# A change to a kernel

A Trainium2 kernel in raw Bass. Each change is traced through the code before it is run; then its result is given, and at the end why.

## The inputs

From the reference program:

~~~python
D_MODEL = 2048
BATCH = 1
SEQ = 256
DEPTH = 1
HEAD_DIM = 128
GRID_W = 64
Q_BLOCK = 128
A_Q_HEADS = 8
A_KV_HEADS = 2
A_GROUP = A_Q_HEADS // A_KV_HEADS
B_HEADS = 8
WIN_ROWS_MAX = 8
WIN_COLS = 16
A_WIDTH = A_Q_HEADS * HEAD_DIM
B_WIDTH = B_HEADS * HEAD_DIM
MIX_WIDTH = A_WIDTH + B_WIDTH
A_KV_WIDTH = A_KV_HEADS * HEAD_DIM
IN_WIDTH = A_WIDTH + 2 * A_KV_WIDTH + 3 * B_WIDTH
D_FF = 4 * D_MODEL
PLE_DIM = 256
ROPE_THETA = 10000.0
ROPE_AXIS_DIM = HEAD_DIM // 2
NORM_EPS = 1e-6
CTX_LEN = 256
D_CONV = D_MODEL // 2
CONV_WIDTH = 31
CONV_PAD = (CONV_WIDTH - 1) // 2
D_HGRN = D_MODEL // 2
HGRN_HEAD_DIM = 128
HGRN_HEADS = D_HGRN // HGRN_HEAD_DIM
HGRN_CHUNK = 64
D_FF_2 = 4 * D_MODEL
N_MOD = 6
EPS = 1e-6
D_IN = 5 * D_HGRN + 2 * D_CONV + 2 * D_MODEL
_drawn_inputs = setup_inputs
def setup_inputs(seed=0):
    out = dict(first_inputs(seed))
    for name, value in second_inputs(seed + 1).items():
        if name != "x":
            out[name + "_2"] = value
    return out
def setup_inputs(seed=0):
    import zlib
    import numpy as np
    out = dict(_drawn_inputs(seed))
    spreads = {}
    factors = {'q_norm': 3.73,
     'k_norm': 3.203,
     'pre_ple_norm': 5.635,
     'ctx_2': 8.0,
     'c_ctx_2': 8.0,
     'b_mod_2': 3.637,
     'norm_pre_mix_2': 5.952,
     'norm_post_mix_2': 7.9,
     'norm_pre_mlp_2': 6.643,
     'norm_post_mlp_2': 7.849,
     'conv_dw_b_2': 64.0,
     'conv_ln_g_2': 64.0,
     'conv_ln_b_2': 200.0,
     'hgrn_lb_logits_2': 8.0,
     'hgrn_norm_g_2': 8.0}
    for name, (base, spread) in spreads.items():
        noise = np.random.default_rng([zlib.crc32(name.encode()), seed]).standard_normal(out[name].shape)
        drawn = base * np.exp(spread * noise) if base else spread * noise
        out[name] = __import__('jax').numpy.asarray(drawn.astype(out[name].dtype))
    for name, factor in factors.items():
        out[name] = (out[name] * factor).astype(out[name].dtype)
    return out
~~~

## The kernel

This version passes the check below. Parts that the changes do not touch are left out, as marked.

~~~python
from contextlib import ExitStack
import numpy as np
import concourse.bass as bass
from concourse import mybir
ALU = mybir.AluOpType
ACT = mybir.ActivationFunctionType
F32 = mybir.dt.float32
F32R = mybir.dt.float32r
I8 = mybir.dt.int8
AX_X = mybir.AxisListType.X
P = 128
T = 256
TH = T // P
D = 2048
KT = D // P
NCH = 512
HD = 128
GRID = 64
ROWS = T // GRID
A_Q, A_KV, B_H = 8, 2, 8
IN1 = (A_Q + 2 * A_KV + 3 * B_H) * HD
DFF = 4 * D
PLE = 256
RPB_R, RPB_C = 15, 31
WIN = 16
EPS = 1e-6
SCALE = float(HD) ** -0.5
DH = 1024
HH = DH // HD
TAPS = 31
NSLOT = 4
# ... lines 32 to 34 left out
VEC_GROUPS = [
    [("pre_mix_norm", 16)],
    [("pre_mlp_norm", 16), ("pre_ple_norm", 16), ("norm_pre_mix_2", 16),
     ("norm_pre_mlp_2", 16), ("norm_post_mix_2", 16), ("norm_post_mlp_2", 16)],
    [("c_2", 64), ("c_ctx_2", 64)],
    [("conv_dw_w_2a", 128)],
# ... lines 41 to 44 left out
COL = {}
# ... lines 46 to 50 left out
NCOL = _n
NCOL_MB = NCOL - 128
LB0 = COL["hgrn_lb_logits_2"]
STACK = 4
ROWS_OF = P // STACK
# ... lines 56 to 62 left out
ROOTS = ["norm0", "post0", "norm1", "normc", "post1", "norm2", "post2", "norm3", "post3", "norm4", "post4"]
RMS = {k: n for n, k in enumerate(ROOTS)}
# ... lines 65 to 80 left out
    ident = np.eye(P, dtype=np.float32)
# ... lines 82 to 98 left out
        for th in range(TH):
# ... lines 100 to 110 left out
def build(nc, I, out):
    ctx = ExitStack()
    with ctx:
# ... lines 114 to 116 left out
        def at(name, shape, dt, offset):
            size = int(np.prod(shape[1:])) * (1 if dt == I8 else 4)
            assert offset + size <= limit, (name, offset + size, limit)
            return nc.alloc_sbuf_tensor_at(name, shape, dt, offset=offset)
# ... lines 121 to 125 left out
        def sem(name):
            return ctx.enter_context(nc.semaphore(name))
        K = 1024
        raw = sb("raw", [P, NSLOT, 2, NCH], F32)
        whi_at = cursor[0]
        whi = sb("whi", [P, NSLOT, 2, NCH], F32R)
        wlo_at = cursor[0]
        wlo = sb("wlo", [P, NSLOT, 2, NCH], F32R)
        xhi_at = cursor[0]
# ... lines 135 to 142 left out
        res = sb("res", [P, TH, D], F32)
        small = sb("small", [P, 2 * P], F32)
        ident = small[:, 0:P]
        ones = small[:, P:2 * P]
        cols = sb("cols", [P, NCOL], F32)
        mcol = sb("mcol", [P, 5, KT], F32)
# ... lines 149 to 156 left out
        stat = sb("stat", [P, 128], F32)
        ngain_at = cursor[0]
        ngain = sb("ngain", [P, NCH], F32)
        c_part = at("c_part", [P, 128], F32, ngain_at)
# ... lines 161 to 165 left out
        yrow = at("yrow", [P, TH, D], F32, work_at)
        gbc = at("gbc", [P, D], F32, work_at + 32 * K)
        rrow = at("rrow", [P, TH, NCH], F32, work_at + 32 * K)
        sqrow = at("sqrow", [P, TH, NCH], F32, work_at + 36 * K)
        erow = at("erow", [P, TH, D], F32, work_at + 16 * K)
        trow = at("trow", [P, TH, D], F32, work_at + 16 * K)
        tjunk = at("tjunk", [P, D], F32, work_at + 32 * K)
# ... lines 173 to 178 stand in the diff
        yjunk = at("yjunk", [P, TH, NCH], F32, xlo_at)
        djunk = at("djunk", [P, TH, NCH], F32, xlo_at + 4 * K)
        x2junk = at("x2junk", [P, D], F32, xlo_at + 8 * K)
# ... lines 182 to 185 left out
        vecs = at("vecs", [P, len(VEC_GROUPS), P], F32, work_at + 52 * K)
# ... lines 187 to 195 left out
        bias_rows = nc.dram_tensor("bias_rows", (GRID, NB), F32, kind="Internal").ap()
# ... lines 197 to 200 left out
        PB = [prob[:, 0], prob[:, 1], prob2[:]]
# ... lines 202 to 208 left out
        lb = at("lb", [P, 2, DH], F32, work_at + 48 * K)
        mask_rows = at("mask_rows", [P, len(LEVELS) + 1, P], F32, xhi_at)
        rows5 = at("rows5", [P, 5, TH, DH], F32, work_at)
        RV, RF, RQ, RG = 0, 1, 3, 4
# ... lines 213 to 235 left out
        def tap_part(x, ct, dd, of_input):
            a, b = max(0, -dd), max(0, dd)
            off = dd if of_input else 0
            if ct < HH // 2:
# ... lines 240 to 245 stand in the diff
        SSTEPS = ["diag"] + LEVELS + ["cross"]
        N_E, N_S = len(ESTEPS), len(SSTEPS)
# ... lines 248 to 254 left out
        ps = ctx.enter_context(nc.psum_tensor("ps", [P, 8, NCH], F32))
# ... lines 256 to 258 left out
        hi_done = sem("hi_done")
        lo_done = sem("lo_done")
        pe_done = sem("pe_done")
        acc_free = sem("acc_free")
# ... lines 263 to 271 left out
        vec_in = sem("vec_in")
        vec_turned = sem("vec_turned")
        vec_cols = sem("vec_cols")
        c_exp = sem("c_exp")
        mod_out = sem("mod_out")
# ... lines 277 to 279 left out
        m_mul = sem("m_mul")
# ... lines 281 to 302 left out
        out_done = sem("out_done")
        ss_done = sem("ss_done")
        ms_done = sem("ms_done")
        rstd_done = sem("rstd_done")
        mcol_done = sem("mcol_done")
        lb_diff = sem("lb_diff")
# ... lines 309 to 315 stand in the diff
        ctx_f = sem("ctx_f")
# ... lines 317 to 331 left out
        kt_done = sem("kt_done")
# ... lines 333 to 342 left out
        oc_done = sem("oc_done")
# ... lines 344 to 346 left out
        on_done = sem("on_done")
# ... lines 348 to 371 left out
        gb_done = sem("gb_done")
        gb_out = sem("gb_out")
        S = {}
# ... lines 375 to 378 left out
            S["res", k] = sem(f"res_{k}")
# ... lines 380 to 382 left out
        for k in ("post0", "post2", "norm3", "post3", "norm4", "post4"):
            S["sq", k] = sem(f"sq_{k}")
# ... lines 385 to 390 stand in the diff
            return w.rearrange("(q k p) n -> p q k n", p=P, k=2)
        w_in, w_o, w_up, w_down = (pieces(I[n][0]) for n in ("w_in", "w_o", "w_up", "w_down"))
        w_gate, w_ple = (pieces(I[n][0]) for n in ("w_ple_gate", "w_ple_proj"))
        SEQ = [("U", c) for c in range(4)] + [("D", c) for c in range(4)]
        SS, SQ = 52, 120
# ... lines 396 to 401 left out
        NSB = DFF // D
        plan = {}
# ... lines 404 to 423 left out
        n_pieces = pc[0]
        MODQ, MOD_AT, SUM_AT, RED_AT = [], {}, {}, {}
        UNITS, UNIT_END = [], []
# ... lines 427 to 456 left out
        def merge(*extras):
            out = {}
            for e in extras:
                for u, f in e.items():
                    out.setdefault(u, []).append(f)
            return {u: (lambda fs=fs: [f() for f in fs]) for u, fs in out.items()}
        def bank(g):
            return 2 * (g % 2)
# ... lines 465 to 467 left out
        def place(table):
            out = {}
            for a, f in table.items():
                out.setdefault(a // 8, {})[a % 8] = f
            return out
# ... lines 473 to 476 left out
        def rows_of(x):
            return x.rearrange("(h p) n -> p h n", p=P)
# ... lines 479 to 488 left out
        def _(sp):
# ... lines 490 to 492 left out
            def vector_loads(first, last):
                for gi, group in list(enumerate(VEC_GROUPS))[first:last]:
                    r = 0
                    for name, rows in group if gi else ():
                        dst = vecs[r:r + rows, gi, :]
                        if name == "conv_dw_w_2a":
                            src = I["conv_dw_w_2"][0].rearrange("a (b p) -> (a b) p", p=P)[0:128]
                        elif name == "conv_dw_w_2b":
                            src = I["conv_dw_w_2"][0].rearrange("a (b p) -> (a b) p", p=P)[128:248]
# ... lines 502 to 509 stand in the diff
                        r += rows
            def bias_rows_out():
                sp.dma_start(bias_rows, bass.AP(I["rel_pos_bias"].tensor, 0, [[0, GRID], [1, NB]])).then_inc(bias_copied, 16)
# ... lines 513 to 521 left out
            def chunk(w, p, col, n=8, s=0, extra=()):
                for u in range(n):
                    load(w[:, u, :, bass.ds(col, NCH)], p + u, s + u)
                    if u in extra:
                        extra[u]()
# ... lines 527 to 547 left out
            def mod_load(q):
                n, r, _, _, _ = MODQ[q]
                if q == n_mlp1_mods:
                    sp.wait_ge(o2_done, NPAIR)
                if q >= MSLOT:
                    done = MODQ[q - MSLOT]
                    sp.wait_ge(m_mul, done[4] + 2 * done[3])
                else:
# ... lines 556 to 562 stand in the diff
            for c in range(4):
                chunk(w_ple, plan["ple"][0] + c, c * NCH, n=1, s=c)
            def mlp(k, up, down):
                for i in range(NSB):
                    for j, (kind, c) in enumerate(SEQ):
                        p = plan[k][0] + 8 * (len(SEQ) * i + j)
                        extra = mod_extra(k, len(SEQ) * i + j, mod_load)
                        if kind == "U":
                            chunk(up, p, i * D + c * NCH, extra=extra)
                        else:
                            for u in range(8):
                                load(down[:, i * 8 + u, :, c * NCH:(c + 1) * NCH], p + u, u)
                                if u in extra:
                                    extra[u]()
# ... lines 577 to 592 left out
                chunk(w_ho, plan["ho"][0] + 4 * c, c * NCH, n=4, extra=mix_slots(MOD_AT, 16 + 4 * c, 4, mod_load))
# ... lines 594 to 604 stand in the diff
                if isinstance(p, int) and p >= n_pieces:
                    return
                act.wait_ge(landed[s % NSLOT], (p - s % NSLOT) * 4 + 16)
                if not (isinstance(p, int) and p < NSLOT):
                    act.wait_ge(pe_done, p - (NSLOT - 1))
                nc.scalar.activation(whi[:, s % NSLOT], raw[:, s % NSLOT], ACT.Copy).then_inc(hi_done, 1)
            def chunk(p, evac=None, n=8, s=0, extra=(), held=0):
                for u in range(n):
                    if u in extra:
                        extra[u]()
                    if u < n - held:
                        split(p + (3 + u), s + 3 + u)
                if evac:
                    act.wait_ge(pe_done, p + n)
                    evac()
# ... lines 620 to 637 left out
            def x_high(g):
                t0 = TG["norm0"][0]
                act.wait_ge(t_done, t0 + g + 1)
                for j in range(2):
                    kt = 2 * g + j
                    ins = nc.scalar.activation(xhi[:, kt], ps[:, TB[(t0 + g) % 2], j * T:(j + 1) * T], ACT.Copy, scale=gain0[:, kt:kt + 1])
                ins.then_inc(t_hi, 1)
            def x_square():
# ... lines 646 to 657 stand in the diff
                    ins = nc.scalar.activation(gqk[:, a * HD:b * HD].rearrange("p (h d) -> p h d", d=HD),
                                               g2[:, n].unsqueeze(1).to_broadcast([P, b - a, HD]), ACT.Copy)
# ... lines 660 to 674 left out
            x_high(2)
            split(2, 2)
# ... lines 677 to 683 stand in the diff
            def turn_out(g):
# ... lines 685 to 687 left out
            def softmax_exp(i):
# ... lines 689 to 691 left out
                for th in range(TH):
                    src = PB[i % 3][:, th] if i < B_H else ps[:, i % 2, th * T:(th + 1) * T]
# ... lines 694 to 781 left out
            def mod_high(k, g, dst, gain, shift):
# ... lines 783 to 788 left out
                for j in range(2):
                    kt = 2 * g + j
# ... lines 791 to 794 left out
                nc.scalar.activation(dst[:, 2 * g:2 * g + 2], tcol[:, g % 2], ACT.Copy).then_inc(t_hi, 1)
            c_first = len(SEQ) * (NSB - 1) * 8
            d_first = c_first + 32
            mlp("mlp1", 0, True, place({1: high1(3), 2: high1(4), 3: high1(5), 4: high1(6), 5: high1(7), 6: norm1_square,
                                        8: embedding_out, c_first: context_in,
# ... lines 800 to 810 stand in the diff
            def sums_load():
                act.wait_ge(m_turned, n_mlp1_units)
                act.dma_start(sums[:].rearrange("p a b -> p (a b)"), I["k_sums"]).then_inc(sums_in, 16)
            def post1_gain():
                act.wait_ge(pe_done, plan["ctx"][0])
# ... lines 816 to 831 left out
            def state_out(d):
                for n in (2 * d, 2 * d + 1):
                    act.wait_ge(st_done, 2 * d + 2)
                    nc.scalar.activation(S0[:, d, n % 2 * NCH:(n % 2 + 1) * NCH], ps[:, 6 + n % 2], ACT.Copy).then_inc(st_out, 1)
            gain2 = col("pre_ple_norm")
            def norm2_high(g):
                if g == 0:
# ... lines 839 to 845 stand in the diff
            for c in range(5):
# ... lines 847 to 1041 left out
            def out_scaled(pair):
                act.wait_ge(on_rstd, pair + 1)
                for j in range(4):
                    c = (2 * pair + j % 2) * HD
                    ins = nc.scalar.activation(rows5[:, RQ, j // 2, c:c + HD], ps[:, 6, j * HD:(j + 1) * HD], ACT.Copy,
                                               scale=stat[:, 44 + j:45 + j])
                ins.then_inc(oc_done, 1)
# ... lines 1049 to 1083 left out
            def o2_high(g):
                t0 = TG["o2"][0]
                act.wait_ge(t_done, t0 + g + 1)
                nc.scalar.activation(hhi[:, HH + 2 * g:HH + 2 * g + 2], ps[:, TB[(t0 + g) % 2]].rearrange("p (a b) -> p a b", a=2),
                                     ACT.Copy).then_inc(t_hi, 1)
            def y_high(g):
                t0 = TG["y"][0]
                act.wait_ge(t_done, t0 + g + 1)
                if g == 4:
                    act.wait_ge(pe_done, plan["wo2"][0])
                nc.scalar.activation(hhi[:, 2 * g:2 * g + 2], ps[:, TB[(t0 + g) % 2]].rearrange("p (a b) -> p a b", a=2), ACT.Copy)\
                    .then_inc(t_hi, 1)
# ... lines 1096 to 1107 stand in the diff
# ... lines 1108 to 1144 left out
            def post4_squares(c):
                act.wait_ge(acc_free, plan["mlp2"][1] + len(SEQ) * NSB - 4 + c + 3)
                if c:
                    act.wait_ge(S["sq", "post4"], c)
                for th in range(TH):
                    ins = nc.scalar.activation(ojunk[:, th], yrow[:, th, c * NCH:(c + 1) * NCH], ACT.Square,
                                               accum_out=stat[:, SS + 4 * th + c:SS + 4 * th + c + 1])
                ins.then_inc(S["sq", "post4"], 1)
            last = 8 * (len(SEQ) * NSB - 4)
# ... lines 1154 to 1162 stand in the diff
                if t >= 2:
# ... lines 1164 to 1170 left out
            def chunk(p, g, hi, lo, n=8, s=0, par=None, inserts=None, tokens=None):
                par = g if par is None else par
                pe.wait_ge(acc_free, g + 1)
                for u in range(n):
# ... lines 1175 to 1177 left out
                    def products(m, a, b):
                        for th in range(TH):
                            for k in range(2):
                                kt = 2 * u + k
                                ins = nc.tensor.matmul(ps[:, bank(par) + th], a[:, kt, th * P:(th + 1) * P],
                                                       b[:, (s + u) % NSLOT, k], start=(kt == 0 and m == 0),
                                                       stop=(kt == 2 * n - 1 and m == 2))
                        return ins
                    if high_ready:
                        high_ready()
                    pe.wait_ge(hi_done, p + (u + 1))
                    products(0, hi, whi)
                    if low_ready:
                        low_ready()
# ... lines 1192 to 1203 stand in the diff
                pe.wait_ge(x_in[max(n for n, (a, b) in enumerate(X_PARTS) if a <= 2 * g * P)], 16)
                turn(TG["norm0"][0] + g, [(j * T + th * P, res[:, th, (2 * g + j) * P:(2 * g + j + 1) * P])
# ... lines 1206 to 1285 left out
            def heads_of(u):
                n = 1 + max(HEAD_KT.index(2 * u), HEAD_KT.index(2 * u + 1))
                return (lambda: pe.wait_ge(o_hi, n)), (lambda: pe.wait_ge(o_lo, n))
# ... lines 1289 to 1295 stand in the diff
                    pe.wait_ge(m_red, q)
# ... lines 1297 to 1320 left out
            def mlp(k, u0, extras, first):
                p0, g0 = plan[k]
                t0 = TG[k][0]
                for i in range(NSB):
                    for j, (kind, c) in enumerate(SEQ):
# ... lines 1326 to 1335 left out
                        def hidden(u, i=i):
# ... lines 1337 to 1342 stand in the diff
                for f in sum_inserts(k, len(SEQ) * NSB).values():
# ... lines 1344 to 1351 left out
            def turn2(g):
                pe.wait_ge(S["res", "post1"], g // 2 + 1)
                norm_turn("norm2", g, res)
# ... lines 1355 to 1369 left out
            def context_state(n):
                d = n // 2
                pe.wait_ge(cs_dec, n + 1)
# ... lines 1373 to 1397 stand in the diff
                      tokens={} if c else {u: (high_of("normc", u), lambda u=u: pe.wait_ge(x_lo, u + 1)) for u in range(8)})
# ... lines 1399 to 1577 left out
            def o2_turn(g):
                pe.wait_ge(on_done, g + 1)
                turn_pair(TG["o2"][0] + g, rows5[:, RQ], 2 * g)
# ... lines 1581 to 1599 stand in the diff
            p0, g0 = plan["ho"]
# ... lines 1601 to 1621 left out
            def mlp2_rest(u):
# ... lines 1623 to 1629 stand in the diff
            steps = [0]
            def step(ins):
                steps[0] += 1
                ins.then_inc(dve_step, 1)
                dve.wait_ge(dve_step, steps[0])
# ... lines 1635 to 1640 left out
            def chunk(p, evac=None, n=8, s=0, extra=(), held=0):
                for u in range(n):
                    if u in extra:
                        extra[u]()
                    if u < n - held:
                        split(p + (3 + u), s + 3 + u)
                if evac:
                    dve.wait_ge(pe_done, p + n)
                    evac()
# ... lines 1650 to 1686 left out
            def lb_softmax():
                dve.wait_ge(lb_exp, 1)
                step(nc.vector.tensor_tensor(l1, l0, l1, ALU.add))
                step(nc.vector.reciprocal(l1, l1))
# ... lines 1691 to 1697 stand in the diff
                nc.vector.tensor_tensor(cc, ce, cc, ALU.mult).then_inc(silu_done, 1)
            assert n0 == 0
            dve.wait_ge(vec_turned, 1)
            nc.vector.tensor_copy(cols[:, 0:KT], ps[:, MB, 0:KT]).then_inc(vec_cols, 1)
# ... lines 1702 to 1787 left out
            mps = ps[:, MB, 0:2 * NMOD * KT].rearrange("p (a b) -> p a b", b=2)
            def mod_total(q):
# ... lines 1790 to 1796 stand in the diff
            def mod_product(q):
# ... lines 1798 to 1801 left out
                for h in range(2):
                    kt = 2 * r + h
# ... lines 1804 to 1812 left out
            def chunk_mean_square(k, at):
                dve.wait_ge(S["sq", k], 4)
                step(nc.vector.tensor_reduce(stat[:, 0:2], stat[:, at:at + 8].rearrange("p (h c) -> p h c", c=4), AX_X, ALU.add))
                nc.vector.tensor_scalar(stat[:, 4:6], stat[:, 0:2], 1.0 / D, EPS, ALU.mult, ALU.add).then_inc(ms_done, 1)
            def psum_gain(k, c, g):
                if c == 3:
                    chunk_mean_square(k, SS)
                dve.wait_ge(S["sq", k], c + 1)
# ... lines 1821 to 1827 stand in the diff
            def post_res(k, row, c):
                dve.wait_ge(rstd_done, RMS[k] + 1)
                cs = slice(c * NCH, (c + 1) * NCH)
                for th in range(TH):
                    ins = nc.vector.scalar_tensor_tensor(out=res[:, th, cs], in0=row[:, th, cs], scalar=stat[:, 8 + th:9 + th],
                                                         in1=res[:, th, cs], op0=ALU.mult, op1=ALU.add)
                ins.then_inc(S["res", k], 1)
# ... lines 1835 to 1856 left out
            def mlp(k, extras):
                p0, g0 = plan[k]
                t0, h0 = TG[k]
                for i in range(NSB):
                    for j, (kind, c) in enumerate(SEQ):
                        n = len(SEQ) * i + j
                        def turned(c=SEQ[j - 1][1], i=i):
                            for h in range(2):
                                dve.wait_ge(t_hi, i * 8 + (h0 + 2 * c + h + 1))
                                kt = 4 * c + 2 * h
                                nc.vector.tensor_tensor(hlo[:, kt:kt + 2], ps[:, TB[(t0 + h) % 2]].rearrange("p (a b) -> p a b", a=2),
                                                        hhi[:, kt:kt + 2].bitcast(F32), ALU.subtract).then_inc(t_free, 1)
                        def down(c=c, g=g0 + n):
                            for th in range(TH):
# ... lines 1871 to 1877 stand in the diff
            bmod = col("b_mod_2", NMOD * KT)
            def mod_of_mixer():
                dve.wait_ge(m_red, n_ctx_units)
                nc.vector.tensor_tensor(modT[:, 0:NX], mps[:, 0:NX, 0], bmod[:, 0:NX], ALU.add)
                nc.vector.tensor_tensor(modT1[:], mps[:, 0:NX, 1], bmod[:, 0:NX], ALU.add).then_inc(mod_out, 1)
# ... lines 1883 to 1923 left out
            def forget(f, d, c, ready, done):
                l = lb[:, d, c:c + NCH].unsqueeze(1).to_broadcast([P, TH, NCH])
                def add_one():
# ... lines 1927 to 1933 stand in the diff
            def ctx_forget(c):
                return forget(cf[:, c // 2 - 1, :, c % 2 * NCH:(c % 2 + 1) * NCH], c // 2 - 1, c % 2 * NCH, ctx_group(c) + 3, ctx_f)
            def post1_chunk(c):
                dve.wait_ge(rstd_done, RMS["post1"] + 1)
                dve.wait_ge(S["gain", "post1"], 16)
                cs = slice(c * NCH, (c + 1) * NCH)
# ... lines 1940 to 1943 left out
                nc.vector.tensor_tensor(res[:, :, cs], res[:, :, cs], yrow[:, :, cs], ALU.add).then_inc(S["res", "post1"], 1)
# ... lines 1945 to 2154 left out
            def row_mean_square():
                dve.wait_ge(S["sq", "norm4"], TH)
                nc.vector.tensor_scalar(stat[:, X2 + 2:X2 + 4], stat[:, X2:X2 + 2], 1.0 / D, None, ALU.mult).then_inc(dve_step, 1)
                steps[0] += 1
            def post3_gain(c):
# ... lines 2160 to 2166 stand in the diff
                b = bank(g0 + c)
                if c < 3:
                    nc.vector.tensor_tensor(yrow[:, :, cs], ps[:, b:b + 2], gbc[:, cs].unsqueeze(1).to_broadcast([P, TH, NCH]),
                                            ALU.mult).then_inc(acc_free, 1)
# ... lines 2171 to 2207 left out
            def last_mods():
                dve.wait_ge(m_red, len(UNITS))
                step(nc.vector.tensor_tensor(modT[:, NM:], mps[:, NM:, 0], bmod[:, NM:], ALU.add))
# ... lines 2211 to 2228 stand in the diff
            nc.gpsimd.memset(half, -0.5).then_inc(half_set, 1)
            for n in range(2):
                nc.gpsimd.memset(stat[:, 82 + n:83 + n], 0.0).then_inc(acc_free, 1)
                nc.gpsimd.memset(stat[:, 86 + n:87 + n], 0.0).then_inc(sq_done, 1)
            def rstd(k):
                pool.wait_ge(ms_done, RMS[k] + 1)
                nc.gpsimd.tensor_tensor(stat[:, 8:10], stat[:, 4:6], stat[:, 64:66], ALU.pow).then_inc(rstd_done, 1)
# ... lines 2236 to 2243 left out
            def mlp(i, k):
                g0 = plan[k][1]
                for j in range(len(SEQ)):
                    if j and SEQ[j - 1][0] == "U":
                        c = SEQ[j - 1][1]
                        for th in range(TH):
                            pool.wait_ge(acc_free, i * len(SEQ) + (g0 + j + 2))
                            pool.wait_ge(t_done, i * 8 + (TG[k][0] + 2 * c))
                            nc.gpsimd.tensor_tensor(sqrow[:, th], rrow[:, th], rrow[:, th], ALU.mult).then_inc(sq_done, 1)
# ... lines 2253 to 2295 left out
            pool.wait_ge(ms_done, RMS["norm4"] + 1)
            nc.gpsimd.tensor_tensor(stat[:, 10:12], stat[:, 4:6], stat[:, 64:66], ALU.pow).then_inc(rstd_done, 1)
            with pool.Fori(0, NSB) as i:
# ... lines 2299 to 2305 stand in the diff
          "w_in_2", "conv_dw_w_2", "conv_dw_b_2", "conv_ln_g_2", "conv_ln_b_2", "conv_pw_w_2", "hgrn_lb_logits_2",
          "hgrn_norm_g_2", "hgrn_out_w_2", "w_out_2", "mlp_w1_2", "mlp_w2_2"]
def kernel(**inputs):
# ... lines 2309 to 2313 left out
    I = {name: nc.dram_tensor(name, a.shape, mybir.dt.from_np(a.dtype), kind="ExternalInput").ap()
# ... lines 2315 to 2319 left out
~~~

## The check

Each version is built for the chip and then run in the instruction-level simulator with its race detector on. The run must end, and the outputs must be finite and agree with the reference within bounds. A version can fail by a data race, a semaphore race, a deadlock, NaN or inf, wrong values, a read of memory that it has not written, or a refusal by the build. The simulator fills memory that was never written with NaN and refuses most reads of bytes that still belong to an earlier tile.

## Change 1, to the kernel above

~~~diff
--- before.py
+++ after.py
@@ -173,6 +173,7 @@
         cjunk = at("cjunk", [P, D], F32, hhi_at)
         gbc1 = at("gbc1", [P, D], F32, hlo_at)
         gbc2 = at("gbc2", [P, D], F32, work_at)
+        y3row = at("y3row", [P, TH, NCH], F32, xhi_at)
         gbc4 = at("gbc4", [P, D], F32, work_at + 16 * K)
         ojunk = at("ojunk", [P, TH, NCH], F32, work_at + 24 * K)
         sig = at("sig", [P, TH, NCH], F32, tcol_at)
@@ -240,6 +241,7 @@
                 return x.rearrange("p (r c) -> p r c", c=GRID)[:, :, a + off:GRID - b + off]
             return x[:, (a + off) * GRID:T + (off - b) * GRID]
         scratch = nc.dram_tensor("x_mid", (P, TH, D), F32, kind="Internal").ap()
+        row_scratch = nc.dram_tensor("row_columns", (3, D), F32, kind="Internal").ap()
         e_scratch = nc.dram_tensor("e_mid", (P, TH, D), F32, kind="Internal").ap()
         NPAIR = HH // 2
         ESTEPS = [("level", u, h) for u in range(4) for h in range(2)] + [("init", 0, 0)]
@@ -309,7 +311,7 @@
         lb_exp = sem("lb_exp")
         e_out = sem("e_out")
         e_in = sem("e_in")
-        lb_turned = sem("lb_turned")
+        lb_out = sem("lb_out")
         lb_rows = sem("lb_rows")
         lb_soft = sem("lb_soft")
         ctx_in = sem("ctx_in")
@@ -385,6 +387,9 @@
         S["y", "post2"] = sem("y_post2")
         y2_sum = sem("y2_sum")
         yx_sum = sem("yx_sum")
+        half_done = sem("half_done")
+        last_sum = sem("last_sum")
+        last_sq = sem("last_sq")
         S["yg", "post2"] = sem("yg_post2")
         S["yg", "post4"] = sem("yg_post4")
         def pieces(w):
@@ -502,8 +507,8 @@
                         elif name == "hgrn_lb_logits_2":
                             src = bass.AP(I[name].tensor, 0, [[P, 32], [1, P]])
                         elif name in ("c_2", "c_ctx_2"):
-                            src = bass.AP(I[name].tensor, 0, [[ROWS_OF, rows], [0, STACK], [1, ROWS_OF]])
-                            dst = dst.rearrange("r (a b) -> r a b", a=STACK)
+                            src = I[name].rearrange("(b p) -> b p", p=ROWS_OF) if name == "c_ctx_2" else I[name][0].rearrange("(b p) -> b p", p=ROWS_OF)
+                            dst = vecs[r:r + rows, gi, 0:ROWS_OF]
                         else:
                             src = I[name][0].rearrange("(b p) -> b p", p=P)
                         sp.dma_start(dst, src).then_inc(vec_in, 16)
@@ -556,7 +561,7 @@
                     sp.wait_ge(o_lo, NHEAD)
                 width = NMOD * D
                 for h in range(2):
-                    src = bass.AP(I["w_mod_2"].tensor, ROWS_OF * (2 * r + h) * width + n * D, [[NCH, STACK], [width, ROWS_OF], [1, NCH]])
+                    src = bass.AP(I["w_mod_2"].tensor, ROWS_OF * (2 * r + h) * width + n * D, [[width, ROWS_OF], [NCH, STACK], [1, NCH]])
                     sp.dma_start(mraw[:, q % MSLOT, h], src).then_inc(m_landed[q % MSLOT], 16)
             for c in range(4):
                 chunk(w_o, plan["o"][0] + 8 * c, c * NCH, extra=mod_extra("o", c, mod_load))
@@ -594,11 +599,12 @@
             for c in range(4):
                 chunk(w_wo2, plan["wo2"][0] + 8 * c, c * NCH, extra=mix_slots(MOD_AT, 32 + 8 * c, 8, mod_load))
             mlp("mlp2", w_up2, w_down2)
-            for c in range(4):
-                cs = slice(c * NCH, (c + 1) * NCH)
-                sp.wait_ge(S["res", "post4"], c + 1)
-                sp.dma_start(rows_of(out[0])[:, :, cs], res[:, :, cs]).then_inc(out_done, 16)
-            sp.wait_ge(out_done, 64)
+            for th in range(TH):
+                for c in range(4):
+                    cs = slice(c * NCH, (c + 1) * NCH)
+                    sp.wait_ge(S["res", "post4"], 4 * th + c + 1)
+                    sp.dma_start(rows_of(out[0])[:, th, cs], res[:, th, cs]).then_inc(out_done, 16)
+            sp.wait_ge(out_done, 16 * 4 * TH)
         @block.scalar
         def _(act):
             def split(p, s):
@@ -646,12 +652,22 @@
                 for landed_part in x_in:
                     act.wait_ge(landed_part, 16)
                 nc.scalar.activation(xjunk[0][:], res[:, 0], ACT.Square, accum_out=stat[:, 0:1]).then_inc(ss_done, 1)
+            def c_repeated():
+                act.wait_ge(vec_in, 16 * sum(len(g) for g in VEC_GROUPS[1:]))
+                gi = [g[0][0] for g in VEC_GROUPS].index("c_2")
+                nc.scalar.activation(c_part[:].rearrange("p (q j) -> p q j", j=STACK), vecs[:, gi, 0:ROWS_OF].unsqueeze(2).to_broadcast([P, ROWS_OF, STACK]),
+                                     ACT.Copy).then_inc(c_exp, 1)
             def c_exps():
                 act.wait_ge(vec_cols, 2)
                 nc.scalar.activation(c_part[:], cols[:, COL["c_2"]:COL["c_2"] + 128], ACT.Exp, scale=-1.0).then_inc(c_exp, 1)
             def lb_exps():
                 act.wait_ge(lb_diff, 1)
                 nc.scalar.activation(cols[:, LB0:], cols[:, LB0:], ACT.Exp).then_inc(lb_exp, 1)
+            def lb_columns_out():
+                act.wait_ge(lb_soft, 1)
+                for d in range(2):
+                    act.dma_start(row_scratch[2, d * DH:(d + 1) * DH].rearrange("(b p) -> p b", p=P), cols[:, LB0 + 16 * d:LB0 + 16 * d + 8],
+                                  allow_slow_non_contiguous=True).then_inc(lb_out, 16)
             def spread_gains():
                 act.wait_ge(gqk_in, 32)
                 for n, (a, b) in enumerate(((0, A_Q), (A_Q, NA))):
@@ -677,7 +693,7 @@
             for c in range(IN1 // NCH):
                 chunk(p0 + 8 * c, evac_scaled(proj, c * NCH, g0 + c, "norm0"),
                       extra={0: {1: lambda: x_high(3), 2: lambda: x_high(4), 3: lambda: x_high(5), 4: lambda: x_high(6),
-                                 5: lambda: x_high(7), 6: x_square}, 2: {0: c_exps, 1: lb_exps}, 3: {2: spread_gains}}.get(c, {}))
+                                 5: lambda: x_high(7), 6: x_square}, 1: {1: c_repeated}, 2: {0: c_exps, 1: lb_exps}, 3: {2: spread_gains}, 4: {0: lb_columns_out}}.get(c, {}))
             act.wait_ge(pe_done, plan["o"][0])
             t0 = TG["attention"][0]
             act.wait_ge(rope_done, 4)
@@ -800,11 +816,18 @@
                                         d_first + 6: lambda: context_square(0), d_first + 7: lambda: context_square(1),
                                         d_first + 10: context_scale,
                                         **{d_first + 15 + 2 * g: (lambda g=g: mod_high("normc", g, xhi, mcol[:, 1], modT1[:, 0:KT])) for g in range(8)}}))
-            def lb_row_out(j):
-                act.wait_ge(lb_turned, j + 1)
-                if j == 0:
-                    act.wait_ge(m_mul, n_mlp1_ops)
-                nc.scalar.activation(lb[:, j // 2, j % 2 * NCH:(j % 2 + 1) * NCH], ps[:, 6 + j % 2], ACT.Copy).then_inc(lb_rows, 1)
+            def lb_rows_in():
+                act.wait_ge(lb_out, 32)
+                act.wait_ge(m_mul, n_mlp1_ops)
+                act.dma_start(lb[:].rearrange("p d n -> p (d n)"), row_scratch[2].partition_broadcast(P)).then_inc(lb_rows, 16)
+            def gate_column_out(n, k):
+                act.wait_ge(mcol_done, k)
+                act.dma_start(row_scratch[n].rearrange("(b p) -> p b", p=P), mcol[:, 3 + n], allow_slow_non_contiguous=True).then_inc(gb_done, 16)
+            def gate_row_in(n, dst):
+                act.wait_ge(gb_done, 16 * n + 16)
+                if n == 0:
+                    act.wait_ge(on_done, NPAIR)
+                act.dma_start(dst[:], row_scratch[n].partition_broadcast(P)).then_inc(gb_out, 16)
             def embedding_in():
                 act.wait_ge(t_done, TG["normc"][0] + 8)
                 act.dma_start(erow[:], e_scratch).then_inc(e_in, 16)
@@ -839,7 +862,7 @@
                     act.wait_ge(ss_done, 2 * WHOLE["norm2"] + 2)
                 plain_high("norm2", g, gain2, hhi)
             ctx_slots = {1: post1_gain, 3: lambda: post1_square(0), 4: lambda: post1_square(1),
-                         **{5 + 2 * j: (lambda j=j: lb_row_out(j)) for j in range(4)}, 12: embedding_in,
+                         5: lb_rows_in, 8: lambda: gate_column_out(0, 3), 12: embedding_in,
                          15: lambda: norm2_square(0), 16: lambda: norm2_square(1),
                          **{18 + 2 * g: (lambda g=g: norm2_high(g)) for g in range(8)}, 21: sums_load, 39: lambda: ctx_log(0)}
             p0 = plan["ctx"][0]
@@ -1096,12 +1119,7 @@
             def reload_rows():
                 act.wait_ge(pe_done, plan["ho"][0])
                 act.dma_start(res[:], scratch).then_inc(reload, 16)
-            def gate_row_out(n, j, dst):
-                act.wait_ge(gb_done, 4 * n + j + 1)
-                nc.scalar.activation(dst[:, j * NCH:(j + 1) * NCH], ps[:, 6 + j % 2], ACT.Copy).then_inc(gb_out, 1)
-            pw_slots = {2: lambda: out_scaled(3), 4: lambda: o2_high(0), 5: lambda: o2_high(1), 7: lambda: o2_high(2), 8: lambda: o2_high(3),
-                        10: lambda: gate_row_out(0, 0, gbc), 11: lambda: gate_row_out(0, 1, gbc),
-                        14: lambda: gate_row_out(0, 2, gbc), 15: lambda: gate_row_out(0, 3, gbc)}
+            pw_slots = {2: lambda: out_scaled(3), 4: lambda: o2_high(0), 5: lambda: o2_high(1), 7: lambda: o2_high(2), 8: lambda: o2_high(3), 10: lambda: gate_row_in(0, gbc)}
             for c in range(4):
                 chunk(pw0 + 4 * c, n=4, extra=slots(pw_slots, 4 * c, 4))
             ho_slots = {4: reload_rows, 8: lambda: y_high(0), 9: lambda: y_high(1), 12: lambda: y_high(2), 13: lambda: y_high(3)}
@@ -1154,9 +1172,12 @@
             high4 = lambda g: mod_high("norm4", g, xhi, mcol[:, 2], modT[:, 3 * KT:4 * KT])
             mlp("mlp2", 16, False, place({0: lambda: [high4(0), high4(1)], 1: lambda: [norm4_row(2), high4(2)], 2: lambda: [norm4_row(3), high4(3)],
                                           **{g: (lambda g=g: high4(g + 1)) for g in range(3, 7)},
-                                          **{146 + 4 * j: (lambda j=j: gate_row_out(1, j, gbc4)) for j in range(4)},
+                                          142: lambda: gate_column_out(1, 5), 150: lambda: gate_row_in(1, gbc4),
                                           **{last + 8 * c + 10: (lambda c=c: post4_squares(c)) for c in range(3)}}))
-            post4_squares(3)
+            for th in range(TH):
+                act.wait_ge(last_sum, th + 1)
+                nc.scalar.activation(ojunk[:, th], yrow[:, th, 3 * NCH:], ACT.Square, accum_out=stat[:, SS + 4 * th + 3:SS + 4 * th + 4])\
+                    .then_inc(last_sq, 1)
         @block.tensor
         def _(pe):
             def turn(t, parts):
@@ -1192,12 +1213,44 @@
                     products(1, lo, whi)
                     pe.wait_ge(lo_done, p + (u + 1))
                     products(2, hi, wlo).then_inc(pe_done, 1)
+            def last_chunk(p, g, hi, lo):
+                pe.wait_ge(acc_free, g + 1)
+                def products(u, th, m, a, b):
+                    for k in range(2):
+                        kt = 2 * u + k
+                        ins = nc.tensor.matmul(ps[:, bank(g) + th], a[:, kt, th * P:(th + 1) * P], b[:, u % NSLOT, k],
+                                               start=kt == 0 and m == 0, stop=kt == KT - 1 and m == 2)
+                    return ins
+                for u in range(8 - NSLOT):
+                    pe.wait_ge(hi_done, p + u + 1)
+                    for th in range(TH):
+                        products(u, th, 0, hi, whi)
+                    for th in range(TH):
+                        products(u, th, 1, lo, whi)
+                    pe.wait_ge(lo_done, p + u + 1)
+                    products(u, 0, 2, hi, wlo)
+                    products(u, 1, 2, hi, wlo).then_inc(pe_done, 1)
+                for u in range(8 - NSLOT, 8):
+                    pe.wait_ge(hi_done, p + u + 1)
+                    products(u, 0, 0, hi, whi)
+                    products(u, 0, 1, lo, whi)
+                    pe.wait_ge(lo_done, p + u + 1)
+                    ins = products(u, 0, 2, hi, wlo)
+                ins.then_inc(half_done, 1)
+                for u in range(8 - NSLOT, 8):
+                    products(u, 1, 0, hi, whi)
+                    products(u, 1, 1, lo, whi)
+                    products(u, 1, 2, hi, wlo).then_inc(pe_done, 1)
             def turn_vectors(first, last):
                 c = sum(n for group in VEC_GROUPS[:first] for _, n in group)
                 for gi, group in enumerate(VEC_GROUPS[first:last], first):
                     rows = sum(n for _, n in group)
                     dst = ps[:, MB, c:c + rows] if c < NCOL_MB else ps[:, 7, 0:rows]
-                    ins = nc.tensor.transpose(dst, vecs[0:rows, gi, :], ident[0:rows, 0:rows])
+                    src = vecs[0:rows, gi, :]
+                    if group[0][0] == "c_2":
+                        pe.wait_ge(c_exp, 1)
+                        src = c_part[:]
+                    ins = nc.tensor.transpose(dst, src, ident[0:rows, 0:rows])
                     c += rows
                 ins.then_inc(vec_turned, 1)
             def x_turn(g):
@@ -1289,7 +1342,7 @@
             def mod_turn(q):
                 m, _, v = UNITS[q]
                 if q == n_mlp1_units:
-                    pe.wait_ge(gb_out, 4)
+                    pe.wait_ge(kt_done, 3 * NPAIR)
                 last = MODQ[PART_LOADS * (m + 1) - 1]
                 pe.wait_ge(m_mul, last[4] + 2 * last[3])
                 if q:
@@ -1337,6 +1390,9 @@
                             return (lambda: pe.wait_ge(t_hi, i * 8 + (TG[k][1] + u + 1))), (lambda: pe.wait_ge(t_free, i * 8 + (t0 + u + 1)))
                         st = (xhi, xlo) if kind == "U" else (hhi, hlo)
                         n = len(SEQ) * i + j
+                        if k == "mlp2" and n == len(SEQ) * NSB - 1:
+                            last_chunk(p0 + 8 * n, g0 + n, *st)
+                            continue
                         chunk(p0 + 8 * n, g0 + n, *st,
                               inserts=merge(extras.get(n, {}), {3: turn_hidden} if j and SEQ[j - 1][0] == "U" else {}, sum_inserts(k, n)),
                               tokens=first if n == 0 else {u: hidden(u) for u in range(8)} if kind == "D" and c == 0 else {})
@@ -1373,25 +1429,14 @@
                 if n >= 2:
                     pe.wait_ge(st_out, n - 1)
                 else:
-                    pe.wait_ge(lb_rows, 4)
+                    pe.wait_ge(mod_out, 2)
                 for h in range(4):
                     c = (n % 2 * 4 + h) * HD
                     for th in range(TH):
                         ins = nc.tensor.matmul(ps[:, 6 + n % 2, h * HD:(h + 1) * HD], lfc[d][:, th, c:c + HD], cv[:, th, c:c + HD],
                                                start=th == 0, stop=th == TH - 1)
                 ins.then_inc(st_done, 1)
-            def lb_turn(j):
-                if j == 0:
-                    pe.wait_ge(lb_soft, 1)
-                    pe.wait_ge(mod_out, 2)
-                elif j >= 2:
-                    pe.wait_ge(lb_rows, j - 1)
-                for b in range(4):
-                    c = LB0 + j // 2 * 16 + j % 2 * 4 + b
-                    ins = nc.tensor.transpose(ps[:, 6 + j % 2, b * P:(b + 1) * P], cols[:, c:c + 1].to_broadcast([P, P]), ident)
-                ins.then_inc(lb_turned, 1)
-            ctx_slots = merge({4 + 2 * j: (lambda j=j: lb_turn(j)) for j in range(4)},
-                              {16 + 2 * g: (lambda g=g: turn2(g)) for g in range(8)})
+            ctx_slots = {16 + 2 * g: (lambda g=g: turn2(g)) for g in range(8)}
             p0, g0 = plan["ctx"]
             for c in range(5):
                 chunk(p0 + 8 * c, g0 + c, xhi, xlo, inserts=slots(ctx_slots, 8 * c),
@@ -1581,19 +1626,8 @@
             def y_turn(g):
                 pe.wait_ge(merged, g // 2 + 1)
                 turn_pair(TG["y"][0] + g, crow, 2 * g)
-            def gate_row(n, k, j):
-                pe.wait_ge(mcol_done, {3: 3, 4: 5}[k])
-                if n == 0 and j % 2 == 0:
-                    pe.wait_ge(oc_done, NPAIR)
-                if 4 * n + j >= 2:
-                    pe.wait_ge(gb_out, 4 * n + j - 1)
-                for b in range(4):
-                    kt = 4 * j + b
-                    ins = nc.tensor.transpose(ps[:, 6 + j % 2, b * P:(b + 1) * P], mcol[:, k, kt:kt + 1].to_broadcast([P, P]), ident)
-                ins.then_inc(gb_done, 1)
             p0, g0 = plan["pw"]
-            pw_slots = {2: lambda: o2_turn(0), 3: lambda: o2_turn(1), 5: lambda: o2_turn(2), 6: lambda: o2_turn(3),
-                        8: lambda: gate_row(0, 3, 0), 9: lambda: gate_row(0, 3, 1), 12: lambda: gate_row(0, 3, 2), 13: lambda: gate_row(0, 3, 3)}
+            pw_slots = {2: lambda: o2_turn(0), 3: lambda: o2_turn(1), 5: lambda: o2_turn(2), 6: lambda: o2_turn(3)}
             for c in range(4):
                 chunk(p0 + 4 * c, g0 + c, uhi, ulo, n=4, inserts=slots(pw_slots, 4 * c, 4),
                       tokens={} if c else {0: (lambda: pe.wait_ge(c_hi, 1), lambda: pe.wait_ge(c_lo, 1))})
@@ -1623,7 +1657,7 @@
                 if u + 2 < 8:
                     norm4_turn(u + 2)
                 pe.wait_ge(x_lo, 16 + u + 1)
-            mlp("mlp2", 16, place({144 + 4 * j: (lambda j=j: gate_row(1, 4, j)) for j in range(4)}),
+            mlp("mlp2", 16, {},
                 {u: (high_of("norm4", u), lambda u=u: mlp2_rest(u)) for u in range(8)})
         @block.vector
         def _(dve):
@@ -1691,7 +1725,7 @@
                 step(nc.vector.tensor_tensor(l0, l0, l1, ALU.mult))
                 nc.vector.tensor_scalar(l0, l0, 2.0 ** -64, None, ALU.max).then_inc(lb_soft, 1)
             def silu_columns():
-                dve.wait_ge(c_exp, 1)
+                dve.wait_ge(c_exp, 2)
                 cc, ce = cols[:, COL["c_2"]:COL["c_2"] + 128], c_part[:]
                 step(nc.vector.tensor_scalar(ce, ce, 1.0, None, ALU.add))
                 step(nc.vector.reciprocal(ce, ce))
@@ -1790,7 +1824,7 @@
                 _, n, v = UNITS[q]
                 dve.wait_ge(m_turned, q + 1)
                 to = mps[:, n * KT:(n + 1) * KT, v].rearrange("p (j b) -> p b j", j=STACK)
-                nc.vector.tensor_reduce(to, ps[:, 7].rearrange("p (b j q) -> p b j q", j=STACK, q=ROWS_OF), AX_X, ALU.add)\
+                nc.vector.tensor_reduce(to, ps[:, 7].rearrange("p (b q j) -> p b j q", j=STACK, q=ROWS_OF), AX_X, ALU.add)\
                     .then_inc(m_red, 1)
             def mod_totals(name, c):
                 return {u: (lambda qs=qs: [mod_total(q) for q in qs]) for u, qs in RED_AT.get((name, c), {}).items()}
@@ -1821,7 +1855,7 @@
                 if k == "post0":
                     dve.wait_ge(S["gain", k], 16)
                 else:
-                    dve.wait_ge(gb_out, 4)
+                    dve.wait_ge(gb_out, 16)
                 cs = slice(c * NCH, (c + 1) * NCH)
                 nc.vector.tensor_tensor(yrow[:, :, cs], ps[:, bank(g):bank(g) + 2], gbc[:, cs].unsqueeze(1).to_broadcast([P, TH, NCH]),
                                         ALU.mult).then_inc(acc_free, 1)
@@ -1871,7 +1905,7 @@
                                 y = yrow[:, th, c * NCH:(c + 1) * NCH]
                                 ins = nc.vector.tensor_tensor(y, ps[:, bank(g) + th], y, ALU.add)
                             ins.then_inc(acc_free, 1)
-                        chunk(p0 + 8 * n, down if kind == "D" and i else None,
+                        chunk(p0 + 8 * n, down if kind == "D" and i and (k == "mlp1" or n < len(SEQ) * NSB - 1) else None,
                               extra=merge(extras.get(n, {}), mod_totals(k, n), mod_extra(k, n, mod_product),
                                           {TURN_U: turned} if j and SEQ[j - 1][0] == "U" else {}))
             NM, NP, NX = 5 * KT, 4 * KT, 2 * KT
@@ -1927,7 +1961,7 @@
                     dve.wait_ge(acc_free, ready)
                     step(nc.vector.tensor_scalar(f, f, 1.0, None, ALU.add))
                 def above():
-                    dve.wait_ge(lb_rows, 4)
+                    dve.wait_ge(lb_rows, 16)
                     step(nc.vector.scalar_tensor_tensor(out=f, in0=l, scalar=-1.0, in1=f, op0=ALU.add, op1=ALU.mult))
                 return {2: add_one, 3: lambda: step(nc.vector.reciprocal(f[:, 0], f[:, 0])),
                         4: lambda: step(nc.vector.reciprocal(f[:, 1], f[:, 1])), 5: above, 6: lambda: nc.vector.tensor_tensor(f, l, f, ALU.subtract).then_inc(done, 1)}
@@ -2160,7 +2194,7 @@
                 if c < 3:
                     dve.wait_ge(S["sq", "post3"], c + 1)
                 if c == 0:
-                    dve.wait_ge(gb_out, 4)
+                    dve.wait_ge(gb_out, 16)
                     dve.wait_ge(reload, 16)
                     dve.wait_ge(merged, 4)
                 cs = slice(c * NCH, (c + 1) * NCH)
@@ -2211,18 +2245,38 @@
                 nc.vector.tensor_tensor(mcol[:, 4], modT[:, NM:], col("norm_post_mlp_2"), ALU.mult).then_inc(mcol_done, 1)
             def post4_gain(c):
                 dve.wait_ge(S["sq", "post4"], c + 1)
-                dve.wait_ge(gb_out, 8)
+                dve.wait_ge(gb_out, 32)
                 cs = slice(c * NCH, (c + 1) * NCH)
                 nc.vector.tensor_tensor(yrow[:, :, cs], yrow[:, :, cs], gbc4[:, cs].unsqueeze(1).to_broadcast([P, TH, NCH]), ALU.mult)\
                     .then_inc(S["yg", "post4"], 1)
             last = 8 * (len(SEQ) * NSB - 4)
             mlp("mlp2", place({0: lambda: [low4(0), norm4_row(2)], 1: lambda: [low4(1), norm4_row(3)],
                                **{g: (lambda g=g: low4(g)) for g in range(2, 8)}, 137: last_mods, **{last + 8 * c + 13: (lambda c=c: post4_gain(c)) for c in range(3)}}))
-            chunk_mean_square("post4", SS)
-            post4_gain(3)
-            for c in range(4):
-                dve.wait_ge(S["yg", "post4"], c + 1)
-                post_res("post4", yrow, c)
+            def last_half(th):
+                b = bank(plan["mlp2"][1] + len(SEQ) * NSB - 1) + th
+                y, cs = yrow[:, th, 3 * NCH:], slice(3 * NCH, D)
+                if th == 0:
+                    dve.wait_ge(half_done, 1)
+                else:
+                    dve.wait_ge(pe_done, n_pieces)
+                nc.vector.tensor_tensor(y, ps[:, b], y, ALU.add).then_inc(last_sum, 1)
+                dve.wait_ge(last_sum, th + 1)
+                nc.vector.tensor_tensor(y3row[:, th], y, gbc4[:, cs], ALU.mult).then_inc(S["yg", "post4"], 1)
+                dve.wait_ge(S["sq", "post4"], 3)
+                dve.wait_ge(last_sq, th + 1)
+                step(nc.vector.tensor_reduce(stat[:, th:th + 1], stat[:, SS + 4 * th:SS + 4 * th + 4], AX_X, ALU.add))
+                nc.vector.tensor_scalar(stat[:, 4 + th:5 + th], stat[:, th:th + 1], 1.0 / D, EPS, ALU.mult, ALU.add).then_inc(ms_done, 1)
+            def last_rows(th):
+                dve.wait_ge(rstd_done, RMS["post4"] + 1 + th)
+                dve.wait_ge(S["yg", "post4"], 4 + th)
+                for c in range(4):
+                    cs = slice(c * NCH, (c + 1) * NCH)
+                    row = yrow[:, th, cs] if c < 3 else y3row[:, th]
+                    nc.vector.scalar_tensor_tensor(out=res[:, th, cs], in0=row, scalar=stat[:, 8 + th:9 + th], in1=res[:, th, cs],
+                                                   op0=ALU.mult, op1=ALU.add).then_inc(S["res", "post4"], 1)
+            for th in range(TH):
+                last_half(th)
+                last_rows(th)
         @block.gpsimd
         def _(pool):
             half = stat[:, 64:80]
@@ -2299,7 +2353,9 @@
                 mlp(i, "mlp2")
             pool.wait_ge(rstd_done, RMS["norm4"] + 1)
             nc.gpsimd.tensor_tensor(stat[:, 12:14], stat[:, 10:12], stat[:, 64:66], ALU.pow).then_inc(half_set, 1)
-            rstd("post4")
+            for th in range(TH):
+                pool.wait_ge(ms_done, RMS["post4"] + 1 + th)
+                nc.gpsimd.tensor_tensor(stat[:, 8 + th:9 + th], stat[:, 4 + th:5 + th], half[:, 0:1], ALU.pow).then_inc(rstd_done, 1)
 INPUTS = ["x", "p", "pre_mix_norm", "w_in", "q_norm", "k_norm", "rel_pos_bias", "w_o", "post_mix_norm", "pre_mlp_norm",
           "w_up", "w_down", "post_mlp_norm", "pre_ple_norm", "w_ple_gate", "w_ple_proj", "post_ple_norm", "c_2", "ctx_2",
           "c_ctx_2", "w_mod_2", "b_mod_2", "norm_pre_mix_2", "norm_post_mix_2", "norm_pre_mlp_2", "norm_post_mlp_2",
~~~

### Trace

1. The diff, in order.
   - `y3row` is added: 4 KiB at `xhi_at`.
   - `row_scratch` is added in DRAM, (3, 2048).
   - Semaphores: `lb_turned` becomes `lb_out`; `half_done`, `last_sum` and `last_sq` are new.
   - SP: `c_2`/`c_ctx_2` load 32 columns once; the `w_mod_2` partition order is swapped; the output leaves in eight DMAs by `th`.
   - ACT: `c_repeated`, `lb_columns_out`, `lb_rows_in`, `gate_column_out`, `gate_row_in` and a final square per half.
   - PE: `last_chunk`; `turn_vectors` reads `c_part`; `lb_turn` and `gate_row` go; `mod_turn` and `context_state` wait on other semaphores.
   - DVE: reduce order, wait counts, `last_half`, `last_rows`.
   - Pool: the last rstd is done per half.

2. Do the repeated `c` columns match the new weight rows? `c_part.rearrange("p (q j) -> p q j", j=STACK)` with q=32, j=4 puts `vecs[r,gi,q]` at column 4q+j. The transpose then has partition 4q+j of column r holding c[32r+q]. The weight source `[[width, ROWS_OF], [NCH, STACK], [1, NCH]]` gives partition 4q+j the row 32(2r+h)+q and column chunk j. These agree: partition 5 is q=1, j=1 in both. The reduce reads bank 7 as `(b q j)` and sums q, leaving `p b j`, and the target `(j b)` is still column 4j+b. The three edits are consistent. The 128 rows by 32 columns of `vecs` that are read are all loaded (64+64 rows).

3. Is `c_part` ordered? ACT's copy increments `c_exp` to 1; PE waits for 1 before the transpose. `c_exps` overwrites `c_part` only after `vec_cols` reaches 2, which follows the turned vectors, and raises `c_exp` to 2. DVE now waits for 2. No reader can take the first increment for the second.

4. Can `c_repeated` lock up? ACT runs it in chunk 1 at u=1, after `split(11)`, which needs `pe_done` 8. PE therefore must not call the later `turn_vectors` before its eighth piece completes. That call and the SP position of `vector_loads` are left out, so this cannot be settled. ACT has already split through piece 11, so a PE insert within pieces 8 to 11 would be satisfied. The ACT wait counts every DMA of groups 1 onward, matching the printed loader, which skips group 0 through `if gi else ()`.

5. Do the lb rows come out the same? The old turn took columns LB0+16d+(0..7). The new DMA takes `LB0 + 16 * d` to +8 into `row_scratch[2, d*DH:...]` as `(b p) -> p b`, the same values. `lb_soft` is awaited first; both DMAs must land (`lb_out` 32) before the broadcast read; DVE waits `lb_rows` 16. Each DMA adds 16, and the Trainium skill's DMA page says only the full count means all data landed; 32 is the total of the two.

6. Does `lb_rows_in` lose an order through PE's `mod_out` 2? The write covers work+48K to 56K. It keeps `m_mul` at `n_mlp1_ops`, the same explicit wait that guarded the old first write. Buffers that PE reads after the products have a different guard, `m_turned`, as in `sums_load`. `vecs`, at +52K, was transposed much earlier. The layout of `mraw` is left out; no printed line places a reader there past `m_mul`.

7. Banks 6 and 7 once `lb_turn` has gone: `context_state` for n=0 and 1 now waits `mod_out` 2 itself, the wait `lb_turn(0)` carried. For n of 2 and 3, `st_out` is unchanged. `mod_turn(n_mlp1_units)` loses `gb_out` 4, which guarded ACT reads of bank 7 by gate rows that no longer exist. It now awaits `kt_done` 12. Its loads follow `o2_done` NPAIR through SP, and PE has passed `o2_turn`, each awaiting `on_done`. The last earlier reader of bank 7 is on left-out lines.

8. Gate rows. `gate_column_out(0, 3)` waits `mcol_done` 3 and writes 16×128 values from `mcol[:, 3]`; `gate_column_out(1, 5)` uses `mcol[:, 4]` after 5, the counts of the removed `{3: 3, 4: 5}`. `gate_row_in(0)` writes `gbc` at +32K to 40K, which is `rows5[:, RG]`. It waits `on_done` NPAIR=4, the final rows that `o2_turn` consumes, and old PE order implied exactly that. `gb_done` is 16 before the first broadcast and 32 before the second; DVE waits `gb_out` 16 then 32. Slots 142 and 150 come after DVE's `last_mods` at 137, and first use of `gbc4` is at 224+13, so no cycle shows.

9. `last_chunk`, with 32 chunks and n=31. For u=0..3 both halves run and `pe_done` rises by four. Pieces 4 to 7 occupy slots 0 to 3; ACT and DVE split piece 7 after `pe_done` of piece 3, already given, so no slot is reused. Half 0 finishes, `half_done` becomes 1, half 1 follows and adds four more. The start flag is set once per bank (`bank(g)` and +1), with u=0, k=0, m=0. DVE reads `bank(g)` while PE writes `bank(g)+1`, so the skill's PSUM bank-collision rule is respected.

10. Does the missing final `acc_free` strand anyone? `post4_squares(2)` waits g0+28+2+3 = g0+33; two initial increments plus chunks through 30 give 2+g0+31 = g0+33. It is met. The Pool waits in `mlp` concern U chunks only.

11. The tail by hand, th=0: the sum goes to `yrow`, `last_sum` 1; DVE waits it, writes `y3row`, `yg` 4. ACT squares after `last_sum` 1, `last_sq` 1. Is `ojunk` reuse ordered on ACT? DVE's `post4_gain(2)` awaited `sq` 3 before that sum, so `last_sum` carries the order. DVE reduces the four partials after `sq` 3 and `last_sq` 1; `ms_done` becomes 11; Pool waits 10+1, writes `stat[:,8]`, `rstd_done` 11; `last_rows(0)` waits 11 and `yg` 4. For th=1 the counts are 12, 12, 5 and 2. Output waits run 1 to 8, and `out_done` is 128.

12. Is `y3row` over live data? `xhi` feeds U chunks, the last being chunk 27. DVE writes after `half_done` from chunk 31, so PE has finished reading. Both halves are written before `last_rows` reads them, with `yg` awaited. The scalar `half[:, 0:1]` is column 64, set to -0.5, and the Pool operands are SBUF.

13. Forecast: the printed counts, indices and orders all close. The riskiest new access is the early `c_part` write with PE's transpose of it, closed for data by `pe.wait_ge(c_exp, 1)` but dependent on an unseen position for progress. The unseen bank 7 history comes second. A pass is the likelier result.

Verdict before the run: it passes the check (chance of passing: 77 in 100).

### Result

The version passed the check. It also gave the right result on a Trainium2 chip.

## Why change 1 passed

A near version was refused by the build:

~~~text
AssertionError: matmul: the stationary operand (lhsT) lowers to [[896, 128], [1, 32], [0, 4]], which must be a [K, M] pattern with exactly one free dimension (got 3 dims including the partition dim); slice or rearrange lhsT so its free dims merge (the compiler back end: "RHS AP can only have one free dimension")
  line 1278, in _: chunk(p0 + 8, g0 + 1, xhi, xlo, inserts={2: other_vectors})
  line 1192, in chunk: inserts[u]()
  line 1265, in other_vectors: turn_vectors(1, len(VEC_GROUPS))
  line 1247, in turn_vectors: ins = nc.tensor.transpose(dst, src, ident[0:rows, 0:rows])
~~~

From that version to this one:

~~~diff
--- before.py
+++ after.py
@@ -653,4 +653,9 @@
                     act.wait_ge(landed_part, 16)
                 nc.scalar.activation(xjunk[0][:], res[:, 0], ACT.Square, accum_out=stat[:, 0:1]).then_inc(ss_done, 1)
+            def c_repeated():
+                act.wait_ge(vec_in, 16 * sum(len(g) for g in VEC_GROUPS[1:]))
+                gi = [g[0][0] for g in VEC_GROUPS].index("c_2")
+                nc.scalar.activation(c_part[:].rearrange("p (q j) -> p q j", j=STACK), vecs[:, gi, 0:ROWS_OF].unsqueeze(2).to_broadcast([P, ROWS_OF, STACK]),
+                                     ACT.Copy).then_inc(c_exp, 1)
             def c_exps():
                 act.wait_ge(vec_cols, 2)
@@ -689,5 +694,5 @@
                 chunk(p0 + 8 * c, evac_scaled(proj, c * NCH, g0 + c, "norm0"),
                       extra={0: {1: lambda: x_high(3), 2: lambda: x_high(4), 3: lambda: x_high(5), 4: lambda: x_high(6),
-                                 5: lambda: x_high(7), 6: x_square}, 2: {0: c_exps, 1: lb_exps}, 3: {2: spread_gains}, 4: {0: lb_columns_out}}.get(c, {}))
+                                 5: lambda: x_high(7), 6: x_square}, 1: {1: c_repeated}, 2: {0: c_exps, 1: lb_exps}, 3: {2: spread_gains}, 4: {0: lb_columns_out}}.get(c, {}))
             act.wait_ge(pe_done, plan["o"][0])
             t0 = TG["attention"][0]
@@ -1244,5 +1249,6 @@
                     src = vecs[0:rows, gi, :]
                     if group[0][0] == "c_2":
-                        src = vecs[0:rows, gi, 0:ROWS_OF].unsqueeze(2).to_broadcast([rows, ROWS_OF, STACK])
+                        pe.wait_ge(c_exp, 1)
+                        src = c_part[:]
                     ins = nc.tensor.transpose(dst, src, ident[0:rows, 0:rows])
                     c += rows
@@ -1720,5 +1726,5 @@
                 nc.vector.tensor_scalar(l0, l0, 2.0 ** -64, None, ALU.max).then_inc(lb_soft, 1)
             def silu_columns():
-                dve.wait_ge(c_exp, 1)
+                dve.wait_ge(c_exp, 2)
                 cc, ce = cols[:, COL["c_2"]:COL["c_2"] + 128], c_part[:]
                 step(nc.vector.tensor_scalar(ce, ce, 1.0, None, ALU.add))
~~~

The easiest place to break was the stationary operand of the `c_2` transpose. Each value must stand four times, because partition 4q+j of a weight tile now holds row q, chunk j. The near version repeated it in the operand, `vecs[0:rows, gi, 0:ROWS_OF].unsqueeze(2).to_broadcast([rows, ROWS_OF, STACK])`. The build refused that as `[[896, 128], [1, 32], [0, 4]]`: a step of 1 followed by a step of 0 cannot merge, and the message demands "exactly one free dimension". That rule comes from the message.

Here ACT does the repeating in `c_repeated`, and PE takes `src = c_part[:]`, declared `[P, 128]`: 128 contiguous columns, one free dimension. The ACT source keeps the broadcast, and this version builds.

The copy brings an order with it. `pe.wait_ge(c_exp, 1)` holds the transpose until the copy is done, and `dve.wait_ge(c_exp, 2)` keeps `silu_columns` waiting for the exponentials. `c_repeated` runs in ACT's chunk 1 after `split(p0 + 11)`, which needs `pe_done` at 8 with `p0` taken as 0. The message shows the PE call in the same chunk, `inserts={2: other_vectors}`, so PE has already issued the eight pieces ACT needs and no cycle forms.

The trace in hindsight. Steps 2 and 3 decided it: value layout and order of `c_part` are right. No step asked whether the transpose's stationary operand has one free dimension, the rule the near version broke.

Step 12 is false in "Both halves are written before `last_rows` reads them". The loop runs `last_half(0)`, `last_rows(0)`, `last_half(1)`, `last_rows(1)`; of `y3row`, `last_rows(0)` reads only `y3row[:, 0]`, with `yg` at 4, before `y3row[:, 1]` is written.

Step 4 left the PE call open; the message prints it at u=2 of chunk 1, inside the range that step found safe. Steps 6 and 7 rested on left-out lines for `mraw` and bank 7. The pass reports no fault there in the simulator, and the chip run gave the right result.

To carry over. When a change feeds a PE transpose or matmul a rearranged or broadcast view, write out the stationary operand's pattern and check that its free dims merge into one; if a copy replaces the view, check the copy's semaphore counts at each reader.
